# A change to a kernel

A Trainium2 kernel in raw Bass. Each change is traced through the code before it is run; then its result is given, and at the end why.

## The inputs

From the reference program:

~~~python
D_MODEL = 1024
BATCH = 1
SEQ = 512
DEPTH = 1
GLA_HEADS = 4
GLA_DK = 128
GLA_DV = 256
GLA_GATE_RANK = 16
GLA_TAU = 16.0
GLA_CHUNK = 64
NSA_HEADS = 8
NSA_GROUPS = 2
NSA_REP = NSA_HEADS // NSA_GROUPS
NSA_DH = 64
NSA_CMP_LEN = 32
NSA_CMP_STRIDE = 16
NSA_SLC_LEN = 64
NSA_N_SEL = 16
NSA_WINDOW = 512
NSA_Q_BLOCK = 128
D_FF = 2816
RMS_EPS = 1e-6
NEG = -1e30
GLA_QK_W = GLA_HEADS * GLA_DK
GLA_V_W = GLA_HEADS * GLA_DV
NSA_Q_W = NSA_HEADS * NSA_DH
NSA_KV_W = NSA_GROUPS * NSA_DH
NSA_GATE_W = NSA_HEADS * 3
IN_SPLITS = (GLA_QK_W, GLA_QK_W, GLA_V_W, GLA_V_W, GLA_GATE_RANK,
             NSA_Q_W, NSA_KV_W, NSA_KV_W, NSA_KV_W, NSA_KV_W, NSA_KV_W, NSA_KV_W,
             NSA_GATE_W, D_MODEL, D_MODEL)
IN_WIDTH = 4 * GLA_QK_W // 2 + 2 * GLA_V_W + GLA_GATE_RANK + NSA_Q_W + 6 * NSA_KV_W + NSA_GATE_W + 2 * D_MODEL
CHUNK = 64
MIX_WIDTH = D_MODEL
CONV_A_WIDTH = D_MODEL // 4
CONV_A_K = 3
CONV_B_WIDTH = D_MODEL // 4
CONV_B_K = 31
SB_HEAD_DIM = 64
def setup_inputs(seed=0):
    out = dict(first_inputs(seed))
    for name, value in second_inputs(seed + 1).items():
        if name != "x":
            out[name + "_2"] = value
    return out
def setup_inputs(seed=0):
    import zlib
    import numpy as np
    out = dict(_drawn_inputs(seed))
    spreads = {}
    factors = {'nsa_cmp_pe_k': 8.0,
     'g_attn_2': 4.689,
     'b_conv_b_2': 64.0,
     'ln_b_g_2': 64.0,
     'ln_b_b_2': 64.0,
     'g_ffn_2': 24.55,
     'g_final_2': 8.075}
    for name, (base, spread) in spreads.items():
        noise = np.random.default_rng([zlib.crc32(name.encode()), seed]).standard_normal(out[name].shape)
        drawn = base * np.exp(spread * noise) if base else spread * noise
        out[name] = jnp.asarray(drawn.astype(out[name].dtype))
    for name, factor in factors.items():
        out[name] = (out[name] * factor).astype(out[name].dtype)
    return out
~~~

## The kernel

This version passes the check below. Parts that the changes do not touch are left out, as marked.

~~~python
from collections import defaultdict
from contextlib import ExitStack
import numpy as np
import concourse.bass as bass
from concourse import mybir
F32 = mybir.dt.float32
F32R = mybir.dt.float32r
U32 = mybir.dt.uint32
ALU = mybir.AluOpType
ACT = mybir.ActivationFunctionType
AXX = mybir.AxisListType.X
P = 128
S = 512
D = 1024
TT = S // P
KD = D // P
# ... lines 17 to 19 left out
GLA_H, DK, DV, RANK, TAU, CHUNK = 4, 128, 256, 16, 16.0, 64
NCH = S // CHUNK
NH, NG, DH = 8, 2, 64
# ... lines 23 to 26 left out
CW, KA, KB = 256, 3, 31
# ... lines 28 to 34 left out
AHEAD = 4
# ... lines 36 to 42 left out
CH = 1024
def cols(start, n):
# ... lines 45 to 53 left out
FFN1_GROUPS = groups_of(D_FF // P, [6, 6, 6, 4])
FFN2_GROUPS = groups_of(D_FF2 // P, [6, 6, 5, 5, 5, 5])
def catalogue():
    out = defaultdict(list)
    def by_column(layer, w, c, nk=KD):
        here = CH // nk
        for a in range(0, len(c), here):
            out[layer].append((layer, w, 0, nk, c[a:a + here]))
    def by_row(layer, w, c, row0, nk):
        here = CH // len(c)
        for a in range(0, nk, here):
            out[layer].append((layer, w, row0 + a * P, min(here, nk - a), c))
# ... lines 66 to 85 left out
    for t0, nt in FFN1_GROUPS:
# ... lines 87 to 98 left out
    for t0, nt in FFN2_GROUPS:
# ... lines 100 to 102 left out
CHUNKS = []
# ... lines 104 to 118 left out
def constants():
# ... lines 120 to 131 left out
    key = np.arange(S)[None, :] - (S - P)
# ... lines 133 to 141 left out
    put("q_scale", DH ** -0.5 / SLOPES[head])
    put("slopes", SLOPES)
    put("minus_slopes", -SLOPES)
# ... lines 145 to 151 stand in the diff
w_lo_pool lin_done lin_act lin_dve squares sumsq rstd_ln rstd scaled_dve scaled_act turned h_hi_made h_lo_made
load_alpha zeroed alpha_done gate_dve gate_act attn_raw attn_made kd_turned kd_rows_made upd_done state_made o_raw
o_squared o_sumsq o_rs o_normed r_sig og_made gate_exp gate_d load_w1k load_w1v load_pek load_pev load_w2k load_w2v
v4_zero win_made hid_raw hid_exp hid_made cmp_kv kc_made v4_made pc_zero cmp_raw cmp_dve cmp_exp pc_turned pc_t_made
cmp_o key_raw key_max key_exp key_w p_scaled_dve p_scaled_act p_turned pt_made pv_done on_hi_made on_lo_made mg_sig
og_hi_made og_lo_dve og_lo_pool mn_sig mixed mx_hi mx_lo_dve mx_lo_pool load_x1 load_gain resid f_hi_made f_lo_made
# ... lines 158 to 165 left out
        self.sem = {name: outer.enter_context(nc.semaphore(name)) for name in SEMAPHORES}
        self.banks = [outer.enter_context(nc.psum_tensor(f"bank{i}", [P, 512], F32)) for i in range(8)]
        self.tile_bank, self.core_bank = {}, {}
        self.tile_of, self.act_count, self.dve_count = {}, [], []
# ... lines 170 to 190 left out
        self.stat = place("stat", self.end, [2, 5, TT])
        self.junk = place("junk", self.end, [512])
        self.h_hi = place("h_hi", self.end, [KD, S], F32R)
        self.h_lo = place("h_lo", self.end, [KD, S], F32R)
# ... lines 195 to 240 left out
        self.gain_row = place("gain_row", self.end, [D])
        at = self.end
        self.acc = place("acc", at, [TT, D])
# ... lines 244 to 271 left out
HALVES = [slice(0, 512), slice(512, 1024)]
SB_WIDTHS = [S - P * j for j in range(TT)]
SB_UNITS = [[(2, 0), (3, SB_WIDTHS[2])], [(1, 0)], [(0, 0)]]
SB_UNIT_WIDTH = [sum(SB_WIDTHS[j] for j, _ in u) for u in SB_UNITS]
SB_UNIT_START = [sum(SB_UNIT_WIDTH[:n]) for n in range(len(SB_UNITS))]
SB_START = {j: SB_UNIT_START[n] + c for n, u in enumerate(SB_UNITS) for j, c in u}
SB_TOTAL = sum(SB_WIDTHS)
KEY_UNITS = [(i, b, g) for i in range(TT) for b in range(2) for g in range(NG)]
KEY_BEFORE = [sum(KEY_UNITS[v][0] + 1 for v in range(u)) for u in range(len(KEY_UNITS) + 1)]
def unit_of(i, b, g):
# ... lines 282 to 287 stand in the diff
            pass
class Order:
    def __init__(self, k, queue=None):
        self.k, self.nc, self.queue, self.covered = k, k and k.nc, queue, {}
        self.used = self.t = self.split = 0
        self.freed, self.h_from, self.last_up = {}, ("norm", 0), None
        self.cat_order, self.guests = [], set()
    def wait_ge(self, name, value):
        if self.covered.get(name, 0) < value:
            self.covered[name] = value
            self.queue.wait_ge(self.k.sem[name], value)
    def tile(self, *key):
        return self.k.tile_of[key]
# ... lines 301 to 315 left out
    def next_chunk(self, layer):
        n = self.used
        self.used += 1
        assert CHUNKS[n][0] == layer, (CHUNKS[n][0], layer)
        return n
    def by_column(self, layer, evacuate, n_tiles, src="h", nk=KD, width=P, f0=0):
        f = 0
        while f < n_tiles:
            n = self.next_chunk(layer)
            here = len(CHUNKS[n][4]) // width
            for w in range(here):
                t = self.t
                self.t += 1
                self.column_tile(t, (evacuate.__name__, f0 + f), n, w, nk, width, src)
                evacuate(f0 + f, t)
                if w == here - 1:
                    self.freed[n] = t
# ... lines 333 to 357 stand in the diff
            order.sort(key=lambda step: step[1])
        for n, i in order:
            if n not in held:
                held[n] = [self.next_chunk(layer)]
                while sum(CHUNKS[c][3] for c in held[n]) < nk:
                    held[n].append(self.next_chunk(layer))
# ... lines 364 to 388 stand in the diff
            self.first_load(n)
# ... lines 390 to 395 stand in the diff
        self.nsa_phase()
        self.merge_phase()
        self.out_begin()
        self.guests.add("up 1")
        finish(self.by_row("out", self.ow_out, KD, tile_by_tile=True))
        self.ffn(1, FFN1_GROUPS, self.up1, self.down1_out)
        self.second_mixers()
        self.guests.add("up 2")
        finish(self.by_row("out 2", self.ow2_out, KD, tile_by_tile=True))
# ... lines 405 to 440 left out
        for n, _ in enumerate(self.by_row("gla v", self.gv_out, KD)):
# ... lines 442 to 452 left out
    def compression_phase(self):
# ... lines 454 to 469 left out
        late = late_fills()
        for n, _ in enumerate(compression()):
# ... lines 472 to 517 left out
        for n, _ in enumerate(core()):
# ... lines 519 to 534 left out
        self.h_from = ("mixed",)
    def up1(self, g, t0, nt):
        for j in range(2 * t0 if g else AHEAD, 2 * (t0 + nt)):
            yield from self.by_column("up 1", self.up_out if j % 2 else self.gate_out, 1, f0=j // 2)
    def up2(self, g, t0, nt):
        done = 0 if g else AHEAD
        yield from self.by_column("up 2", self.ff_out, nt - done, f0=t0 + done)
    def ffn(self, layer, groups, up, down_out):
        self.ffn_begin(layer)
        if layer == 1:
# ... lines 545 to 551 stand in the diff
            else:
                self.last_up = self.t
# ... lines 554 to 561 stand in the diff
            yield
            self.sb_logs(h, n)
            yield
    def stick(self, h):
# ... lines 566 to 576 left out
    def second_mixers(self):
# ... lines 578 to 584 left out
        def norm_b():
            for step in range(5):
                self.norm_b_step(step)
                if step == 4:
                    self.cats_made += [2, 3]
# ... lines 590 to 598 stand in the diff
            next(tiles_qk)
            for _ in range(3):
                next(on_vector, None)
        def rest():
            for _ in range(2):
                yield next(tiles_qk)
            yield from self.by_column("ac ah 2", self.ac_out, 2)
            yield from self.by_column("ac ah 2", self.ah_out, 2)
            for _ in range(2):
# ... lines 608 to 643 left out
        self.h_from = ("cat",)
# ... lines 645 to 662 left out
    def mg_out(self, f, t): pass
    def mn_out(self, f, t): pass
    def pg_out(self, f, t): pass
    def pn_out(self, f, t): pass
    def ow_out(self, n, i, t):
        if n == 1:
            self.turn_behind(1, i, t)
    def gate_out(self, f, t): pass
    def up_out(self, f, t): pass
# ... lines 672 to 678 stand in the diff
    def qk2_out(self, f, t): pass
    def ac_out(self, f, t): pass
    def ah_out(self, f, t): pass
    def ab_out(self, f, t):
        self.cats_made.append(f)
    def ow2_out(self, n, i, t):
        if n == 1:
            self.turn_behind(3, i, t)
class Listing(Order):
    def __init__(self):
        super().__init__(None)
        self.layers = catalogue()
    def next_chunk(self, layer):
        CHUNKS.append(self.layers[layer].pop(0))
# ... lines 693 to 698 stand in the diff
GUESTS = {n: (layer, m) for layer in ("up 1", "up 2")
          for m, n in enumerate([n for n, c in enumerate(CHUNKS) if c[0] == layer][:AHEAD])}
REGULAR = [n for n in range(len(CHUNKS)) if n not in GUESTS]
SLOT = {n: r % NW for r, n in enumerate(REGULAR)}
BEFORE = {n: REGULAR[r - NW] for r, n in enumerate(REGULAR) if r >= NW}
ON_POOL = [n % 5 == 0 for n in range(len(CHUNKS))]
LO_COUNT = [sum(ON_POOL[m] == ON_POOL[n] for m in range(n + 1)) for n in range(len(CHUNKS))]
class Tally(Order):
    def count(self, key):
        self.k.tile_of[key] = len(self.k.act_count)
        for letter, counts in (("A", self.k.act_count), ("D", self.k.dve_count)):
            before = max((c for c in counts if c), default=0)
# ... lines 711 to 718 stand in the diff
class SyncProgram(Order):
    def load(self, name, to, source):
        self.nc.sync.dma_start(to, source).then_inc(self.k.sem[name], 16)
# ... lines 722 to 739 left out
    def load_w1_k(self):
        self.wait_ge("lin_dve", self.by_dve("qk_out", 2 * GLA_H - 1))
# ... lines 742 to 756 left out
        self.load("load_x1", k.x1[:, :, :], self.x_rows())
        self.gain("norm_mix_post", k.T["norm_mix_post"][0])
    def gain(self, name, source):
# ... lines 760 to 766 stand in the diff
        self.wait_ge("on_lo_made", 2 * TT)
        self.load("load_wa", k.C("cmp_dist")[:, 0:2 * KA], k.T["taps_a"])
        self.load("load_wb", k.C("cmp_mask")[:, 0:2 * KB], k.T["taps_b"])
# ... lines 770 to 772 left out
    def down2_out(self, g, n, i, t):
        if n == 1 and g == len(FFN2_GROUPS) - 1:
            rows = self.k.out.rearrange("a (i p) d -> (a p) i d", p=P)
            for half in range(2):
                self.wait_ge("fin", 2 * i + half + 1)
# ... lines 778 to 780 left out
class TensorProgram(Order):
# ... lines 782 to 799 left out
        bank = self.take("linear", ("tile", t), *ends)
# ... lines 801 to 803 left out
    def input_of(self, src):
        k = self.k
        if src == "h":
            return k.h_hi, k.h_lo
        if src == "og":
            return k.og_hi, k.og_lo
        if src == "on":
# ... lines 811 to 820 stand in the diff
                self.wait_ge("cat_lo", self.cat_order.index(j) + 1)
        elif src == "og":
            self.wait_ge("og_lo_dve" if j % 2 else "og_lo_pool", j // 2 + 1)
        elif src == "on":
            self.wait_ge("on_lo_made", 2 * TT)
        else:
            _, layer, t0, _ = src
            self.wait_ge("f_lo_made", (layer - 1) * (D_FF // P) + t0 + j + 1)
    def column_tile(self, t, key, n, w, nk, width, src):
        c = len(CHUNKS[n][4])
        hi, lo = (a[:, 0:nk * c].rearrange("p (k c) -> p k c", k=nk) for a in self.k.halves_of(n))
        in_hi, in_lo = self.input_of(src)
        o = self.take_linear(t)[0:width, :]
        cols = slice(w * width, (w + 1) * width)
        for j in range(nk):
            self.input_ready(src, j)
            self.chunk_ready(n)
            self.nc.tensor.matmul(o, hi[:, j, cols], in_hi[:, j, :], start=(j == 0), stop=False)
# ... lines 839 to 860 stand in the diff
        c = len(CHUNKS[held[0]][4])
        in_hi, in_lo = self.input_of(src)
        o = self.take_linear(t)[:, 0:c]
        rows = slice(P * i, P * i + P)
        for j in range(nk):
# ... lines 866 to 872 stand in the diff
            done = self.nc.tensor.matmul(o, in_hi[:, j, rows], lo, start=False, stop=(j == nk - 1))
        done.then_inc(self.k.sem["lin_done"], 1)
    def setup(self):
        self.wait_ge("got_con", 16)
    def turn(self, stage, i):
        k = self.k
        rows = [k.x0, k.acc, k.acc, k.acc][stage][:, i, :]
        q = TT * stage + i
        for half in range(2):
            bank = self.take("core", ("turn", stage, i, half), ("h_lo_made", KD * q + 4 * half + 4))
            self.wait_ge("scaled_dve", q + 1)
            self.wait_ge("scaled_act", q + 1)
            for j in range(4):
                m = self.nc.tensor.transpose(bank[:, P * j:P * j + P], rows[:, P * (4 * half + j):P * (4 * half + j + 1)],
                                             k.C("ident"))
            m.then_inc(k.sem["turned"], 1)
    def gla_gate_in(self, h):
        k = self.k
        bank = self.take("core", ("gate", h), ("gate_dve", 5 * h + 1))
        self.wait_ge("load_alpha", 16)
        self.wait_ge("lin_act", self.by_act("ga_out", 0))
        self.nc.tensor.matmul(bank[:, :], k.w_alpha[0:RANK, DK * h:DK * (h + 1)], k.a_low[0:RANK, :], start=True,
                              stop=True).then_inc(k.sem["alpha_done"], 1)
    def gla_attn(self, h):
        k = self.k
        qkd = k.qkd[:, h % 2, :, :]
        bank = self.take("core", ("attn", h), ("attn_made", h + 1))
        self.wait_ge("lin_dve", self.by_dve("qk_out", 2 * h + 1))
# ... lines 901 to 906 left out
        bank = self.take("core", ("kd", h), ("kd_rows_made", h + 1))
# ... lines 908 to 910 left out
    def gla_update(self, h, g):
        k = self.k
        last = [[3, 4], [7, 6]][g]
        pair = [self.take("core", ("update", h, g, b), ("state_made", 7 * h + last[b])) for b in range(2)]
        self.wait_ge("kd_rows_made", h + 1)
        self.wait_ge("lin_act", self.by_act("gv_out", 1, TT - 1))
# ... lines 917 to 923 left out
        bank = self.take("core", ("o", h, j), ("o_normed", 2 * h + j + 1))
# ... lines 925 to 937 left out
        bank = self.take("core", ("o_sumsq", h), ("o_rs", 2 * h + 1))
# ... lines 939 to 955 left out
        bank = self.take("core", ("cmp", x), ends)
# ... lines 957 to 965 left out
    def cmp_score(self, i):
        k = self.k
        self.wait_ge("kc_made", 1)
        self.wait_ge("lin_act", self.by_act("nq_out", REP - 1))
        for g in range(NG):
            bank = self.take("score", ("cmp_score", i, g), ("cmp_dve", 10 * i + g + 1))
            rows = slice(DH * g, DH * g + DH)
# ... lines 973 to 979 left out
        bank = self.take("turns", ("pc", i), ("pc_t_made", i + 1))
# ... lines 981 to 985 left out
    def cmp_value(self, i):
# ... lines 987 to 989 left out
        self.wait_ge("lin_act", self.by_act("nv_out", 0, TT - 1))
# ... lines 991 to 995 left out
    def key_score(self, u, j):
        k = self.k
        i, b, g = KEY_UNITS[u]
        rows = slice(DH * g, DH * g + DH)
        bank = self.take("score", ("score", u, j), ("key_max", 8 * u + 2 * j + 1))
        self.wait_ge("lin_act", self.by_act("nk_out", b))
# ... lines 1002 to 1006 left out
        bank = self.take("turns", ("turned", at), ("pt_made", at + 1))
# ... lines 1008 to 1029 left out
    def norm_b_step(self, step):
# ... lines 1031 to 1033 left out
        if step == 0:
            bank = self.take("linear", ("norm_b", 0), ("nb_dve", 2))
            self.wait_ge("conv_b", 2 * KB)
            of = [k.cat[:, 2 + f, :] for f in range(2)]
        else:
            bank = self.take("linear", ("norm_b", 1), ("nb_act", 3))
            self.wait_ge("nb_act", 2)
            of = [k.gb[:, f, 0:S] for f in range(2)]
# ... lines 1042 to 1044 left out
    def sb_scores(self, h, n):
        k = self.k
        f, r = h // 2, DH * (h % 2)
        bank = self.take("z", ("z", h, n), ("a_made", 3 * h + n + 1))
        self.wait_ge("lin_act", self.by_act("qk2_out", 2 * f + 1))
# ... lines 1050 to 1055 left out
        bank = k.banks[k.core_bank["z", h, n]]
# ... lines 1057 to 1068 left out
    def sb_values(self, h, n):
# ... lines 1070 to 1076 left out
        self.wait_ge("lin_act", self.by_act("v2_out", 0, TT - 1))
        self.wait_ge("a_made", 3 * h + n + 1)
        for j, _ in SB_UNITS[n]:
# ... lines 1080 to 1083 left out
class ScalarProgram(Order):
    def act(self, out, in_, function, **how):
        return self.nc.scalar.activation(out, in_, function, **how)
    def exp_ln_tables(self):
        self.nc.scalar.preload_act_table_set("natural_log_exp_and_others")
    def bank(self, *key):
        return self.k.banks[self.k.core_bank[key]]
    def setup(self):
# ... lines 1092 to 1097 left out
        self.act(k.block_r[:, :], k.C("block"), ACT.Copy).then_inc(k.sem["consts_r"], 1)
        self.wait_ge("got_vec", 16)
        self.squares = 0
    def split_chunk(self, n, size, free):
# ... lines 1102 to 1111 left out
        self.act(k.halves_of(n)[0][:, 0:size], k.w_raw[:, n % NRAW, 0:size], ACT.Copy).then_inc(k.sem["w_hi"], 1)
    def square(self, which, i, n, source):
# ... lines 1114 to 1116 left out
        self.act(k.junk[:, :], source, ACT.Square, accum_out=k.stat[:, which, n, i:i + 1]).then_inc(k.sem["squares"], 1)
    def x0_squares(self, i):
        self.wait_ge(f"x0_load{i}", 16)
        for n in range(2):
            self.square(1, i, n, self.k.x0[:, i, HALVES[n]])
    def rstd(self, which, i, index):
        k = self.k
        total, log, out = (k.stat[:, which, n, i:i + 1] for n in (2, 3, 4))
        self.wait_ge("sumsq", index + 1)
        self.act(log, total, ACT.Ln, bias=k.C("eps")[:, 0:1], scale=1.0 / D).then_inc(k.sem["rstd_ln"], 1)
        self.wait_ge("rstd_ln", index + 1)
        self.act(out, log, ACT.Exp, scale=-0.5).then_inc(k.sem["rstd"], 1)
    def residual(self, stage, i, t):
# ... lines 1130 to 1136 stand in the diff
        to, rows = [(k.x0, k.x0), (k.acc, k.x1), (k.acc, k.x1), (k.acc, k.x1)][stage]
        index = rstd_index(stage, i)
        self.rstd(1, i, index)
        self.wait_ge("rstd", index + 1)
        self.act(to[:, i, HALVES[1]], rows[:, i, HALVES[1]], ACT.Copy,
                 scale=k.stat[:, 1, 4, i:i + 1]).then_inc(k.sem["scaled_act"], 1)
        self.h_free = [None, t, self.last_up, t][stage]
    def turn(self, stage, i):
        k = self.k
        gain = ["norm_mix_pre", "norm_ffn_pre", "g_attn_2", "g_ffn_2"][stage]
        q = TT * stage + i
        for half in range(2):
            bank = self.bank("turn", stage, i, half)
            self.wait_ge("turned", 2 * q + half + 1)
            if stage in (1, 3):
                self.wait_ge("lin_done", self.tile("ow_out" if stage == 1 else "ow2_out", 1, i) + 1)
            if stage == 2:
                self.wait_ge("lin_done", self.last_up)
            for j in range(4):
                f = 4 * half + j
                self.act(k.h_hi[:, f, P * i:P * i + P], bank[:, P * j:P * j + P], ACT.Copy,
                         scale=k.V(gain, f)).then_inc(k.sem["h_hi_made"], 1)
    def copy_out(self, to, t, **how):
# ... lines 1160 to 1162 left out
        self.act(to, source[:, 0:S], ACT.Copy, **how).then_inc(k.sem["lin_act"], 1)
    def sigmoid(self, to, t, signal, index):
        k = self.k
        self.wait_ge("lin_done", t + 1)
        self.act(to, self.bank("tile", t)[:, :], ACT.Exp, scale=-1.0).then_inc(k.sem["lin_act"], 1)
        self.wait_ge("lin_act", k.act_count[t])
        self.act(to, to, ACT.Ln, bias=1.0).then_inc(k.sem[signal], 1)
        self.wait_ge(signal, 2 * index + 1)
        self.act(to, to, ACT.Exp, scale=-1.0).then_inc(k.sem[signal], 1)
# ... lines 1172 to 1175 left out
    def nv_out(self, n, i, t):
# ... lines 1177 to 1179 left out
        self.act(k.nsa_g[:, i, :], o[:, 2 * P:2 * P + 24], ACT.Exp, scale=-1.0).then_inc(k.sem["gate_exp"], 1)
        self.act(k.nsa_v[:, i, :], o[:, 0:2 * P], ACT.Copy).then_inc(k.sem["lin_act"], 1)
# ... lines 1182 to 1190 left out
    def nq_out(self, f, t):
        self.wait_ge("hid_raw", 1)
        self.copy_out(self.k.nsa_q[:, f, :], t, scale=self.k.C("q_scale")[:, f:f + 1])
    def mg_out(self, f, t):
        self.sigmoid(self.k.mix_gates[:, f, :], t, "mg_sig", f)
    def mn_out(self, f, t):
        self.wait_ge("mixed", f - 1 if f > 1 else 0)
        self.sigmoid(self.k.nsa_gates[:, f % 2, :], t, "mn_sig", f)
    def ow_out(self, n, i, t):
        k = self.k
# ... lines 1201 to 1207 stand in the diff
        self.wait_ge("f_lo_made", f - 1 if f > 1 else 0)
        self.wait_ge("lin_done", t + 1)
        self.act(k.ft[:, f % 2, :], self.bank("tile", t)[:, :], ACT.Silu).then_inc(k.sem["lin_act"], 1)
    def f_high(self, f, g, groups, down):
        k = self.k
        at = f - groups[g][0] - (D_FF // P if down == "down2_out" else 0)
        if g > 1:
            self.wait_ge("lin_done", self.tile(down, g - 2, 1, TT - 1) + 1)
        self.act(k.f_hi[:, g % 2, at, :], k.ft[:, f % 2, :], ACT.Copy).then_inc(k.sem["f_hi_made"], 1)
    def up_out(self, f, t):
        g = group_of(FFN1_GROUPS, f)
        self.wait_ge("lin_dve", self.k.dve_count[t])
        self.f_high(f, g, FFN1_GROUPS, "down1_out")
    def ff_out(self, f, t):
# ... lines 1222 to 1226 left out
        self.act(k.ft[:, at % 2, :], self.bank("tile", t)[:, :], ACT.Relu).then_inc(k.sem["lin_act"], 1)
        self.wait_ge("f_squared", f + 1)
        self.f_high(at, g, FFN2_GROUPS, "down2_out")
    def down1_out(self, g, n, i, t):
        if g == len(FFN1_GROUPS) - 1:
            self.wait_ge("lin_dve", self.k.dve_count[t])
            self.square(0, i, n, self.k.acc[:, i, HALVES[n]])
        super().down1_out(g, n, i, t)
    def down2_out(self, g, n, i, t):
        if g == len(FFN2_GROUPS) - 1:
            self.wait_ge("lin_dve", self.k.dve_count[t])
# ... lines 1238 to 1240 left out
    def v2_out(self, n, i, t):
# ... lines 1242 to 1251 left out
    def glu_out(self, f, t):
# ... lines 1253 to 1259 left out
    def ow2_out(self, n, i, t):
        self.wait_ge("lin_dve", self.k.dve_count[t])
# ... lines 1262 to 1270 left out
    def gla_gate_exp(self, h):
# ... lines 1272 to 1275 left out
        self.act(k.gs[:, 3, :], b, ACT.Exp, scale=1 / TAU).then_inc(k.sem["gate_act"], 1)
        self.act(k.gs[:, 4, :], b, ACT.Exp, scale=-1 / TAU).then_inc(k.sem["gate_act"], 1)
        if h > 1:
            self.wait_ge("state_made", 7 * (h - 1))
        self.act(k.decay[:, h % 2, :], b_last.squeeze(), ACT.Exp, scale=1 / TAU).then_inc(k.sem["gate_act"], 1)
        self.wait_ge("gate_dve", 5 * h + 5)
        self.act(e, e, ACT.Exp, scale=1 / TAU).then_inc(k.sem["gate_act"], 1)
    def gla_kd(self, h):
# ... lines 1284 to 1286 left out
        self.act(k.kd_rows[:, :, :].rearrange("p a c -> p (a c)"), self.bank("kd", h)[:, :],
                 ACT.Copy).then_inc(k.sem["kd_rows_made"], 1)
# ... lines 1289 to 1292 left out
    def gla_norm(self, h):
# ... lines 1294 to 1296 left out
        self.act(rs, self.bank("o_sumsq", h)[:, :], ACT.Ln, bias=k.C("eps")[:, 0:1],
                 scale=1.0 / DV).then_inc(k.sem["o_rs"], 1)
        self.wait_ge("o_rs", 2 * h + 1)
        self.act(rs, rs, ACT.Exp, scale=-0.5).then_inc(k.sem["o_rs"], 1)
    def cmp_silu(self, x):
# ... lines 1302 to 1304 left out
        self.act(k.hid[:, 0, 0:NCMP], self.bank("hid", x)[:, 0:NCMP], ACT.Exp,
                 scale=-1.0).then_inc(k.sem["hid_exp"], 1)
# ... lines 1307 to 1317 left out
        self.act(p, p, ACT.Exp, scale=float(SLOPES[REP * g + j]), bias=k.sc[:, 0, c0 + REP + j:c0 + REP + j + 1],
                 accum_out=k.sc[:, 1, c0 + j:c0 + j + 1]).then_inc(k.sem["key_exp"], 1)
    def key_weigh(self, u):
# ... lines 1321 to 1323 left out
        for j in SCALED_BY_ACT:
            p = k.probs[:, u % 2, j, 0:P * (i + 1)]
            self.act(p, p, ACT.Copy, scale=k.sc[:, 2, 8 * (u % 2) + j:8 * (u % 2) + j + 1]).then_inc(
                k.sem["p_scaled_act"], 1)
    def key_turn(self, u, kb):
# ... lines 1329 to 1333 left out
        self.act(k.probs_t[:, at % 3, :], self.bank("turned", at)[:, :], ACT.Copy).then_inc(k.sem["pt_made"], 1)
    def nsa_out(self, i):
        k = self.k
        self.wait_ge("pv_done", KEY_BEFORE[4 * i + 4])
        for g in range(NG):
            rows = slice(DH * g, DH * g + DH)
            o = self.bank("nsa_o", i, g)[0:DH, :].rearrange("p (f q) -> p f q", f=REP)
            self.act(k.on_hi[rows, :, P * i:P * i + P], o, ACT.Copy).then_inc(k.sem["on_hi_made"], 1)
    def og_split(self, f):
# ... lines 1343 to 1345 left out
        self.act(k.og_hi[:, f, :], k.o_gla[:, f, :], ACT.Copy).then_inc(k.sem["og_hi_made"], 1)
    def mixed_split(self, f, t):
# ... lines 1348 to 1350 left out
        self.act(k.h_hi[:, f, :], k.o_gla[:, f, :], ACT.Copy).then_inc(k.sem["mx_hi"], 1)
    def norm_b_step(self, step):
# ... lines 1353 to 1359 left out
        if step == 2:
            self.wait_ge("nb_pe", 2)
            self.act(scratch[0], self.bank("norm_b", 1)[:, :], ACT.Ln, bias=k.C("eps")[:, 1:2],
                     scale=1.0 / CW).then_inc(k.sem["nb_act"], 1)
            self.wait_ge("nb_act", 3)
            self.act(scratch[0], scratch[0], ACT.Exp, scale=-0.5).then_inc(k.sem["nb_act"], 1)
# ... lines 1366 to 1369 left out
    def sb_scores(self, h, n):
# ... lines 1371 to 1384 left out
        self.act(t, t, ACT.Exp, scale=-1.0).then_inc(k.sem["sp_act"], 1)
# ... lines 1386 to 1395 left out
    def sb_out(self, h):
        k = self.k
        self.wait_ge("vals", 3 * h + 3)
        self.act(k.cat[:, 4 + h // 2, :], k.banks[1][:, :], ACT.Copy).then_inc(k.sem["cat_o"], 1)
    def cat_split(self, f, count, t):
        k = self.k
        if f < 2:
            self.wait_ge("lin_dve", self.by_dve("ab_out", f))
# ... lines 1404 to 1408 left out
        self.act(k.h_hi[:, f, :], k.cat[:, f, :], ACT.Copy).then_inc(k.sem["cat_hi"], 1)
class VectorProgram(Order):
    def bank(self, *key):
        return self.k.banks[self.k.core_bank[key]]
# ... lines 1413 to 1417 left out
    def split_chunk(self, n, size, free):
        k = self.k
        if not ON_POOL[n]:
            hi, lo = (half[:, 0:size] for half in k.halves_of(n))
# ... lines 1422 to 1429 left out
    def residual(self, stage, i, t):
        if stage not in (1, 2):
            return
        k = self.k
        index = rstd_index(stage, i, 0)
        self.rstd(0, i, index)
# ... lines 1436 to 1451 stand in the diff
        to, rows = [(k.x0, k.x0), (k.acc, k.x1), (k.acc, k.x1), (k.acc, k.x1)][stage]
        index = rstd_index(stage, i)
        self.rstd(1, i, index)
        self.wait_ge("rstd", index + 1)
        self.nc.vector.tensor_scalar(to[:, i, HALVES[0]], rows[:, i, HALVES[0]], k.stat[:, 1, 4, i:i + 1], None,
                                     ALU.mult).then_inc(k.sem["scaled_dve"], 1)
    def turn(self, stage, i):
        k = self.k
        gain = ["norm_mix_pre", "norm_ffn_pre", "g_attn_2", "g_ffn_2"][stage]
        q = TT * stage + i
        for half in range(2):
            bank = self.bank("turn", stage, i, half)
            self.wait_ge("h_hi_made", KD * q + 4 * half + 4)
            for j in range(4):
                f = 4 * half + j
                at = (slice(None), f, slice(P * i, P * i + P))
                self.nc.vector.scalar_tensor_tensor(k.h_lo[at], bank[:, P * j:P * j + P], k.V(gain, f),
                                                    k.h_hi[at].bitcast(F32), ALU.mult,
                                                    ALU.subtract).then_inc(k.sem["h_lo_made"], 1)
    def gla_gate_in(self, h):
# ... lines 1472 to 1474 left out
        if h:
            self.wait_ge("lin_dve", self.by_dve("qk_out", 2 * h - 1))
# ... lines 1477 to 1479 left out
        self.nc.vector.scalar_tensor_tensor(e, x, -1.0, x, ALU.mult, ALU.min).then_inc(k.sem["gate_dve"], 1)
    def gla_gate_sum(self, h):
# ... lines 1482 to 1489 left out
        self.nc.vector.tensor_tensor_scan(b, k.reset[:, :], x, 0.0, ALU.mult, ALU.add).then_inc(k.sem["gate_dve"], 1)
# ... lines 1491 to 1493 left out
    def qk_out(self, f, t):
# ... lines 1495 to 1500 left out
        if f % 2 == 0:
            if h > 1:
                self.wait_ge("o_normed", 2 * (h - 1))
            self.nc.vector.scalar_tensor_tensor(qkd[:, 0, :], o, DK ** -0.5, k.gs[:, 3, :], ALU.mult,
                                                ALU.mult).then_inc(k.sem["lin_dve"], 1)
        else:
            self.tt(qkd[:, 1, :], o, k.gs[:, 4, :], ALU.mult)
            self.tt(qkd[:, 2, :], o, k.gs[:, 1, :], ALU.mult).then_inc(k.sem["lin_dve"], 1)
# ... lines 1509 to 1530 left out
    def gla_norm(self, h):
        k = self.k
        self.wait_ge("o_rs", 2 * h + 2)
        for j in range(2):
            self.nc.vector.scalar_tensor_tensor(k.o_gla[:, 2 * h + j, :], self.bank("o", h, j)[:, :],
                                                k.V("gla_norm_g", j), k.qkd[:, h % 2, 0, :], ALU.mult,
                                                ALU.mult).then_inc(k.sem["o_normed"], 1)
# ... lines 1538 to 1544 left out
    def gr_out(self, f, t):
# ... lines 1546 to 1548 left out
        self.tt(r, r, self.bank("tile", t)[:, :], ALU.mult).then_inc(k.sem["lin_dve"], 1)
    def pg_out(self, f, t):
# ... lines 1551 to 1554 left out
        self.tt(k.o_gla[:, f, :], self.bank("tile", t)[:, :], k.mix_gates[:, f, :], ALU.mult).then_inc(
            k.sem["lin_dve"], 1)
    def pn_out(self, f, t):
# ... lines 1558 to 1561 left out
        self.tt(g, self.bank("tile", t)[:, :], g, ALU.mult).then_inc(k.sem["lin_dve"], 1)
        self.wait_ge("lin_dve", k.dve_count[t])
        self.tt(k.o_gla[:, f, :], k.o_gla[:, f, :], g, ALU.add).then_inc(k.sem["mixed"], 1)
    def f_low(self, f, g, t0):
        k = self.k
        hi = k.f_hi[:, g % 2, f - t0, :]
        self.wait_ge("f_hi_made", f + 1)
        self.tt(k.f_lo[:, g % 2, f - t0, :], k.ft[:, f % 2, :], hi.bitcast(F32), ALU.subtract).then_inc(
            k.sem["f_lo_made"], 1)
    def up_out(self, f, t):
# ... lines 1572 to 1575 left out
        self.wait_ge("lin_act", k.act_count[t - 1])
        self.tt(s, s, self.bank("tile", t)[:, :], ALU.mult).then_inc(k.sem["lin_dve"], 1)
        self.f_low(f, g, FFN1_GROUPS[g][0])
    def ff_out(self, f, t):
# ... lines 1580 to 1583 left out
        self.wait_ge("lin_act", k.act_count[t])
        self.tt(s, s, s, ALU.mult).then_inc(k.sem["f_squared"], 1)
        self.f_low(at, g, D_FF // P + FFN2_GROUPS[g][0])
    def down1_out(self, g, n, i, t):
        k = self.k
        a = k.acc[:, i, HALVES[n]]
        o = self.bank("tile", t)[:, :]
        self.wait_ge("lin_done", t + 1)
        if g == 0:
            self.nc.vector.tensor_copy(a, o).then_inc(k.sem["lin_dve"], 1)
        else:
            self.wait_ge("lin_dve", self.by_dve("down1_out", g - 1, n, i))
            self.tt(a, a, o, ALU.add).then_inc(k.sem["lin_dve"], 1)
        super().down1_out(g, n, i, t)
    def down2_out(self, g, n, i, t):
# ... lines 1599 to 1601 left out
        if g:
            self.wait_ge("lin_dve", self.by_dve("down2_out", g - 1, n, i))
        self.tt(x, x, self.bank("tile", t)[:, :], ALU.add).then_inc(k.sem["lin_dve"], 1)
        if n == 1 and g == len(FFN2_GROUPS) - 1:
# ... lines 1606 to 1609 left out
            for half in HALVES:
                self.nc.vector.scalar_tensor_tensor(k.acc[:, i, half], k.x1[:, i, half], k.stat[:, 1, 4, i:i + 1],
                                                    k.gain_row[:, half], ALU.mult, ALU.mult).then_inc(k.sem["fin"], 1)
    def glu_out(self, f, t):
# ... lines 1614 to 1641 left out
        for half in range(2):
# ... lines 1643 to 1657 left out
        bank = self.bank("cmp", x)
# ... lines 1659 to 1677 left out
    def cmp_softmax(self, i):
        k = self.k
        made = k.sem["cmp_dve"]
# ... lines 1681 to 1737 left out
    def nsa_out(self, i):
        k = self.k
        for g in range(NG):
            rows = slice(DH * g, DH * g + DH)
# ... lines 1742 to 1796 left out
    def sb_logs(self, h, n):
# ... lines 1798 to 1800 left out
        made = k.sem["sp_dve"]
        before = SP_HEAD * h + SP_BEFORE[n]
# ... lines 1803 to 1808 left out
        hi, lo = k.sp_hi[:, h % 2, own], k.sp_lo[:, h % 2, own]
# ... lines 1810 to 1820 left out
class PoolProgram(Order):
    def setup(self):
        self.wait_ge("got_con", 16)
    def split_chunk(self, n, size, free):
        k = self.k
        if ON_POOL[n]:
            hi, lo = (half[:, 0:size] for half in k.halves_of(n))
# ... lines 1828 to 1869 left out
    return next(g for g, (t0, nt) in enumerate(groups) if t0 <= f < t0 + nt)
def program(nc, T, wstream, vectors, consts, out):
    with ExitStack() as outer:
# ... lines 1873 to 1876 left out
        def _(e):
            TensorProgram(k, e).run()
        @block.scalar
        def _(e):
            ScalarProgram(k, e).run()
        @block.vector
        def _(e):
            VectorProgram(k, e).run()
        @block.gpsimd
        def _(e):
            PoolProgram(k, e).run()
        @block.sync
        def _(e):
# ... lines 1890 to 1899 left out
    for _, name, row0, nk, c in plan():
# ... lines 1901 to 1935 left out
~~~

## The check

Each version is built for the chip and then run in the instruction-level simulator with its race detector on. The run must end, and the outputs must be finite and agree with the reference within bounds. A version can fail by a data race, a semaphore race, a deadlock, NaN or inf, wrong values, a read of memory that it has not written, or a refusal by the build. The simulator fills memory that was never written with NaN and refuses most reads of bytes that still belong to an earlier tile.

## Change 1, to the kernel above

~~~diff
--- before.py
+++ after.py
@@ -145,7 +145,7 @@
     return out
 NW, NRAW = 8, 3
 READ_BY = dict(ga_out="A", gv_out="A", qk_out="D", nv_out="A", cv_out="A", gr_out="AD", nk_out="A", nq_out="A",
-               mg_out="A", mn_out="A", pg_out="D", pn_out="D", ow_out="A", gate_out="A", up_out="D", down1_out="D",
+               mg_out="A", mn_out="A", pg_out="D", pn_out="D", ow_out="D", gate_out="A", up_out="D", down1_out="D",
                glu_out="A", v2_out="A", qk2_out="A", ac_out="A", ah_out="D", ab_out="D", ow2_out="D", ff_out="A",
                down2_out="D")
 SEMAPHORES = """got_con got_vec consts_r x0_load0 x0_load1 x0_load2 x0_load3 raw_load0 raw_load1 raw_load2 w_hi w_lo_dve
@@ -282,6 +282,8 @@
     return (i * 2 + b) * NG + g
 def rstd_index(stage, i, which=1):
     return [i, TT + 2 * i + which, 3 * TT + 2 * i + which, 5 * TT + i, 6 * TT + i][stage]
+def residual_count(stage, i, n):
+    return 2 * i + n + 1 if stage == 1 else 2 * TT + 4 * i + 2 * n + 2
 def finish(*steps):
     for s in steps:
         for _ in s:
@@ -333,25 +335,24 @@
                 self.bring(PACE)
                 f += 1
                 yield
-    def in_halves(self, layer, stage, tiles):
-        held, n, w, here = [], None, 0, 0
+    def first_halves(self, layer, stage, tiles):
+        self.held = []
         for evacuate, f in tiles:
-            if w == here:
-                n, w = self.next_chunk(layer), 0
-                here = len(CHUNKS[n][4]) // P
-            held.append((self.t, evacuate, f, n, w, w == here - 1))
-            self.column_half(self.t, (evacuate.__name__, f), n, w, 0, stage)
-            self.t += 1
-            w += 1
+            n = self.next_chunk(layer)
+            self.held.append((evacuate, f, n))
+            self.column_half((evacuate.__name__, f), n, 0, stage)
+            yield
+    def second_halves(self, stage):
         self.turn(stage, TT - 1)
         self.h_from = ("norm", stage)
-        for t, evacuate, f, n, w, last in held:
-            self.column_half(t, (evacuate.__name__, f), n, w, 1, stage)
+        for evacuate, f, n in self.held:
+            t = self.t
+            self.t += 1
+            self.column_half((evacuate.__name__, f), n, 1, stage)
             evacuate(f, t)
-            if last:
-                self.freed[n] = t
+            self.freed[n] = t
             self.bring(PACE)
-    def by_row(self, layer, evacuate, nk, src="h", halves=(0, 1), tile_by_tile=False, tag=()):
+    def by_row(self, layer, evacuate, nk, src="h", halves=(0, 1), tile_by_tile=False, tag=(), late=()):
         held = {}
         order = [(n, i) for n in halves for i in range(TT)]
         if tile_by_tile:
@@ -364,25 +365,20 @@
             t = self.t
             self.t += 1
             self.row_tile(t, (evacuate.__name__, *tag, n, i), held[n], i, nk, src)
-            evacuate(*tag, n, i, t)
+            if i not in late:
+                evacuate(*tag, n, i, t)
             if i == TT - 1:
                 for c in held[n]:
                     self.freed[c] = t
             self.bring(PACE)
             yield
     def turn_behind(self, stage, i, t):
-        if i == TT - 1:
-            self.residual(stage, i, t)
-            self.turn(stage, i - 1)
-            self.scale(stage, i, t)
-            if stage == 0:
-                self.turn(stage, i)
-                self.h_from = ("norm", stage)
-            return
-        if i:
+        if 0 < i < TT - 1:
             self.turn(stage, i - 1)
         self.residual(stage, i, t)
         self.scale(stage, i, t)
+        if i == TT - 1:
+            self.turn(stage, i - 1)
     def run(self):
         self.setup()
         for n in range(NRAW):
@@ -390,6 +386,8 @@
         for i in range(TT):
             self.x0_squares(i)
             self.turn_behind(0, i, None)
+        self.turn(0, TT - 1)
+        self.h_from = ("norm", 0)
         self.bring(NW)
         self.gla_phase()
         self.compression_phase()
@@ -545,7 +543,8 @@
             first = [(self.up_out if j % 2 else self.gate_out, j // 2) for j in range(AHEAD)]
         else:
             first = [(self.ff_out, f) for f in range(AHEAD)]
-        self.in_halves(f"up {layer}", 2 * layer - 1, first)
+        finish(self.first_halves(f"up {layer}", 2 * layer - 1, first))
+        self.second_halves(2 * layer - 1)
         for g in range(len(groups) + 1):
             if g < len(groups):
                 finish(up(g, *groups[g]))
@@ -554,8 +553,12 @@
                 self.exp_ln_tables()
             if g:
                 t0, nt = groups[g - 1]
-                finish(self.by_row(f"down {layer}", down_out, nt, src=("f", layer, t0, g - 1),
-                                   tile_by_tile=(g == len(groups)), tag=(g - 1,)))
+                last = g == len(groups)
+                rows = self.by_row(f"down {layer}", down_out, nt, src=("f", layer, t0, g - 1), tile_by_tile=last,
+                                   tag=(g - 1,), late=(2, 3) if last and layer == 1 else ())
+                for n, _ in enumerate(rows):
+                    if last and layer == 1 and n in (5, 6):
+                        self.turn(2, n - 5)
     def softplus(self, h):
         for n in range(len(SB_UNITS)):
             self.sb_scores(h, n)
@@ -590,9 +593,20 @@
                     self.exp_ln_tables()
                 yield
         on_vector, norm = conv_b(), norm_b()
-        self.in_halves("glu 2", 2, [(self.glu_out, f) for f in range(4)])
-        for _ in self.by_row("v 2", self.v2_out, KD, halves=(0,)):
-            for _ in range(3):
+        glu = self.first_halves("glu 2", 2, [(self.glu_out, f) for f in range(4)])
+        rows = self.by_row("v 2", self.v2_out, KD, halves=(0,))
+        self.down1_late(2)
+        next(glu)
+        next(glu)
+        self.turn(2, 2)
+        self.down1_late(3)
+        finish(glu)
+        self.h_from = ("norm", 2)
+        next(rows)
+        next(rows)
+        self.second_halves(2)
+        for _ in rows:
+            for _ in range(6):
                 next(on_vector, None)
         tiles_qk = self.by_column("qk 2", self.qk2_out, 8)
         for _ in range(4):
@@ -672,7 +686,11 @@
     def ff_out(self, f, t): pass
     def down1_out(self, g, n, i, t):
         if n == 1 and g == len(FFN1_GROUPS) - 1:
-            self.turn_behind(2, i, t)
+            self.residual(2, i, t)
+            self.scale(2, i, t)
+    def down1_late(self, i):
+        for n in range(2):
+            self.down1_out(len(FFN1_GROUPS) - 1, n, i, self.tile("down1_out", len(FFN1_GROUPS) - 1, n, i))
     def down2_out(self, g, n, i, t): pass
     def glu_out(self, f, t): pass
     def v2_out(self, n, i, t): pass
@@ -693,6 +711,8 @@
         return len(CHUNKS) - 1
     def bring(self, most):
         pass
+    def tile(self, *key):
+        return None
 Listing().run()
 SIZES = [nk * len(c) for _, _, _, nk, c in CHUNKS]
 assert max(SIZES) <= CH
@@ -711,8 +731,8 @@
             counts.append(before + 1 if letter in READ_BY[key[0]] else None)
     def column_tile(self, t, key, *_):
         self.count(key)
-    def column_half(self, t, key, n, w, half, stage):
-        if half == 0:
+    def column_half(self, key, n, half, stage):
+        if half == 1:
             self.count(key)
     def row_tile(self, t, key, *_):
         self.count(key)
@@ -760,7 +780,7 @@
         self.load("load_gain", self.k.gain_row[:, :], source.partition_broadcast(P))
     def ffn_begin(self, layer):
         if layer == 1:
-            self.wait_ge("resid", 4 * TT)
+            self.wait_ge("resid", residual_count(1, TT - 1, 1))
             self.gain("norm_ffn_post", self.k.T["norm_ffn_post"][0])
     def second_begin(self):
         k = self.k
@@ -811,10 +831,10 @@
             return k.on_hi, k.on_lo
         _, _, _, g = src
         return k.f_hi[:, g % 2, :, :], k.f_lo[:, g % 2, :, :]
-    def input_ready(self, src, j):
+    def input_ready(self, src, j, i=TT - 1):
         if src == "h":
             if self.h_from[0] == "norm":
-                self.wait_ge("h_lo_made", TT * KD * self.h_from[1] + KD * (TT - 1) + j + 1)
+                self.wait_ge("h_lo_made", TT * KD * self.h_from[1] + KD * i + j + 1)
             elif self.h_from[0] == "mixed":
                 self.wait_ge("mx_lo_dve" if j % 2 else "mx_lo_pool", j // 2 + 1)
             else:
@@ -839,22 +859,22 @@
             self.nc.tensor.matmul(o, lo[:, j, cols], in_hi[:, j, :], start=False, stop=False)
             done = self.nc.tensor.matmul(o, hi[:, j, cols], in_lo[:, j, :], start=False, stop=(j == nk - 1))
         done.then_inc(self.k.sem["lin_done"], 1)
-    def column_half(self, t, key, n, w, half, stage):
-        k = self.k
+    def column_half(self, key, n, half, stage):
+        k = self.k
+        t = self.tile(*key)
         c = len(CHUNKS[n][4])
         hi, lo = (a[:, 0:KD * c].rearrange("p (k c) -> p k c", k=KD) for a in k.halves_of(n))
         tokens = slice(S // 2 * half, S // 2 * (half + 1))
         if half == 0:
             self.take_linear(t)
         o = k.banks[k.core_bank["tile", t]][:, tokens]
-        cols = slice(w * P, (w + 1) * P)
         newest = TT * stage + TT // 2 * (half + 1) - 1
         for j in range(KD):
             self.wait_ge("h_lo_made", KD * newest + j + 1)
             self.chunk_ready(n)
-            self.nc.tensor.matmul(o, hi[:, j, cols], k.h_hi[:, j, tokens], start=(j == 0), stop=False)
-            self.nc.tensor.matmul(o, lo[:, j, cols], k.h_hi[:, j, tokens], start=False, stop=False)
-            done = self.nc.tensor.matmul(o, hi[:, j, cols], k.h_lo[:, j, tokens], start=False, stop=(j == KD - 1))
+            self.nc.tensor.matmul(o, hi[:, j, :], k.h_hi[:, j, tokens], start=(j == 0), stop=False)
+            self.nc.tensor.matmul(o, lo[:, j, :], k.h_hi[:, j, tokens], start=False, stop=False)
+            done = self.nc.tensor.matmul(o, hi[:, j, :], k.h_lo[:, j, tokens], start=False, stop=(j == KD - 1))
         if half == 1:
             done.then_inc(k.sem["lin_done"], 1)
     def row_tile(self, t, key, held, i, nk, src):
@@ -866,7 +886,7 @@
             n = held[j // CHUNKS[held[0]][3]]
             at = j % CHUNKS[held[0]][3] * c
             hi, lo = (a[:, at:at + c] for a in self.k.halves_of(n))
-            self.input_ready(src, j)
+            self.input_ready(src, j, i)
             self.chunk_ready(n)
             self.nc.tensor.matmul(o, in_hi[:, j, rows], hi, start=(j == 0), stop=False)
             self.nc.tensor.matmul(o, in_lo[:, j, rows], hi, start=False, stop=False)
@@ -1130,7 +1150,7 @@
         if stage in (1, 2):
             self.rstd(0, i, rstd_index(stage, i, 0))
             for n in range(2):
-                self.wait_ge("resid", 4 * (TT * (stage - 1) + i) + 2 * n + 2)
+                self.wait_ge("resid", residual_count(stage, i, n))
                 self.square(1, i, n, self.k.x1[:, i, HALVES[n]])
     def scale(self, stage, i, t):
         k = self.k
@@ -1201,7 +1221,6 @@
         o = self.bank("tile", t)
         self.wait_ge("lin_done", t + 1)
         self.square(0, i, n, o[:, :])
-        self.act(k.acc[:, i, HALVES[n]], o[:, :], ACT.Copy).then_inc(k.sem["lin_act"], 1)
         super().ow_out(n, i, t)
     def gate_out(self, f, t):
         k = self.k
@@ -1436,16 +1455,17 @@
         self.wait_ge("rstd", index + 1)
         self.wait_ge("load_gain", 16 * stage)
         if stage == 1:
-            self.wait_ge("lin_act", k.act_count[t])
             self.wait_ge("load_x1", 16)
         else:
             self.wait_ge("lin_dve", k.dve_count[t])
         for n in range(2):
             a, x = k.acc[:, i, HALVES[n]], k.x1[:, i, HALVES[n]]
-            done = 4 * (TT * (stage - 1) + i) + 2 * n
-            self.nc.vector.scalar_tensor_tensor(a, a, k.stat[:, 0, 4, i:i + 1], k.gain_row[:, HALVES[n]], ALU.mult,
-                                                ALU.mult).then_inc(k.sem["resid"], 1)
-            self.wait_ge("resid", done + 1)
+            here = t - 1 + n
+            of = self.bank("tile", here)[:, :] if stage == 1 else a
+            made, done = ("lin_dve", k.dve_count[here]) if stage == 1 else ("resid", residual_count(2, i, n) - 1)
+            self.nc.vector.scalar_tensor_tensor(a, of, k.stat[:, 0, 4, i:i + 1], k.gain_row[:, HALVES[n]], ALU.mult,
+                                                ALU.mult).then_inc(k.sem[made], 1)
+            self.wait_ge(made, done)
             self.tt(x, x, a, ALU.add).then_inc(k.sem["resid"], 1)
     def scale(self, stage, i, t):
         k = self.k
~~~

### Trace

1. The hunks in order.
   - `READ_BY`: `ow_out` goes from "A" to "D", so its bank is freed by `lin_dve`.
   - `residual_count` is new: values of `resid`.
   - `in_halves` splits into `first_halves` and `second_halves`: tile numbers, linear banks, `freed`.
   - `by_row` gains `late`; `turn_behind` is rearranged; `run` adds `turn(0, 3)`.
   - `ffn`: last down 1 group evacuates i = 2, 3 late and turns stage 2 tiles 0 and 1 inside the loop.
   - `second_mixers`: new order of late evacuation, glu halves, two v 2 tiles; conv steps 3 to 6.
   - `down1_out`, `down1_late`, `Listing.tile`, and `Tally.column_half` counting at half 1.
   - `ffn_begin`: wait of 8 in place of 16.
   - `input_ready` takes `i`; `column_half` looks `t` up and drops `w`.
   - Scalar: `resid` waits renumbered; the copy of `ow_out` into `acc` removed.
   - Vector: stage 1 residual reads the PSUM bank.

2. Stage 0. Trips give: i=0 residual and scale; i=1 `turn(0,0)`, residual, scale; i=2 `turn(0,1)`, residual, scale; i=3 residual, scale, `turn(0,2)`; then `turn(0, TT - 1)`. Every tile is turned once, in order, after its scale. Closed by `self.turn(0, TT - 1)` after the loop.

3. ow_out bank freed by the Vector count alone. Does ScalarE's `self.square(0, i, n, o[:, :])` still read it then? Rows go tile by tile: (0,i), then (1,i). Both squares feed `sumsq`, ScalarE's `rstd` waits on it, and VectorE waits on `rstd` before reading either bank. So `lin_dve` at `dve_count[t-1]` or `dve_count[t]` implies both squares ended, and the two engines never read one bank together. `here = t - 1 + n` names (0,i) and (1,i), matching the count order. Closed by `self.wait_ge("rstd", index + 1)`.

4. Operands of the new instruction: `of` in PSUM, `gain_row` in SBUF, a `[P,1]` scalar in `stat`, output `acc` in SBUF. The Trainium skill's PSUM page allows VectorE one PSUM tensor input. The later add reads `a` after a wait on `lin_dve`, so the same-engine read-after-write is covered, as the VectorE page requires. `acc` overlays earlier tensors: the first writer is now VectorE, but its `rstd` wait follows ScalarE squares that waited `lin_done`, so the old order carries over. `load_x1` and `load_gain` waits remain.

5. `resid` counts. Stage 1 increments once per half: after (i,n) it is 2i+n+1; last (3,1) is 8, the value in `ffn_begin`. Stage 2 starts at 8: at (0,0) the product makes 9, the sum 10; the waits are 9 and 10. At (3,1) they are 23 and 24. ScalarE uses the same function. It waits for both sums before `scale` overwrites the second half of `acc`. The reload of the final gain row is in no printed line; whether it waits on `resid` with an old total of 32 cannot be read here.

6. Progress in stage 1: PE issues (0,i), (1,i), then `turn(1,i-1)`. Evacuating (0,i) now needs (1,i) too, so two live linear banks are needed. `first_halves` already holds `AHEAD` = 4, so the linear pool of that phase is larger. At i=3, residual and scale precede `turn(1,2)`, and PE needs only the scale of tile 2 for that turn. No cycle.

7. Up 1 halves. One chunk per tile: `here = CH // nk` is 1024/8 = 128 columns, so `hi[:, j, :]` is 128 wide. The first half waits `KD * newest` with newest = 4+1, tiles turned by `turn_behind`. The second half follows `turn(1,3)`. `lin_done` increments only at half 1, and `Tally` counts at half 1, so numbers and increments agree. gate and up stay adjacent, so `act_count[t - 1]` in `up_out` is the gate.

8. Last down 1 group, tiles 0..7 = (0,0),(1,0),(0,1),(1,1),(0,2),(1,2),(0,3),(1,3). Tiles 4..7 keep their banks. `turn(2,0)` comes after trip 5 and `turn(2,1)` after trip 6; both scales were issued at trips 1 and 3. The h buffers are overwritten after `self.wait_ge("lin_done", self.last_up)`, and down tiles read `f_hi`, not h. Late evacuation follows tile order 4,5 then 6,7, so `lin_dve` values agree with `dve_count`; no other such increment stands between.

9. Is there a bank deadlock? At the peak PE holds four glu banks and wants two for v 2: six. The pool size is in left-out lines. With six linear banks, down tiles 6 and 7 reuse those of 0 and 1, glu takes those of tiles 2, 3, 4, 5, and v 2 takes those of 6 and 7. Tile 4 and 5 banks need `down1_late(2)`, issued before glu 2 and 3. Tile 6 and 7 banks need `down1_late(3)`, issued before the rows. The placement of the two `next(glu)` and two `next(rows)` fits six exactly. A pool of four would stall at the first row, but no printed line gives four.

10. Are chunks present without `bring` in `first_halves`? The last group has 4 row blocks of 512 columns, two blocks a chunk, two chunks a half, four slots. Four others can hold glu. Trips 6 and 7 free the four and each brings more, which can supply v 2's chunks before `second_mixers`. `freed[n]` for glu is set in `second_halves`, so no slot is reused while half 1 still needs it.

11. Numbering here: `rows` consumes T and T+1 first, then `second_halves` T+2..T+5. PE completes in that order: half 0 has no increment, v 2 tiles increment, then glu half 1. `Tally` runs the same order. PE asks for glu's bank before T, but by a key already in `tile_of`. In `Listing`, `tile` returns None and the stub `down1_out` reaches no lookup.

12. Early v 2 rows: (0,0) and (0,1) read only tokens 0..127 and 128..255. `input_ready` with i=0 waits 64+j+1, i=1 waits 72+j+1: exactly `turn(2,0)` and `turn(2,1)`. h_lo is made in f order and follows h_hi. `turn(2,3)` writes other columns. v 2's destination is now written before `turn(2,3)` reads `acc`; the layout that would show an overlap is left out. Conv steps: 2 remaining trips of 6 equal 4 of 3, after glu is evacuated.

13. Engine orders around the turns. ScalarE and VectorE: late(2), `turn(2,2)`, late(3), v 2, `turn(2,3)`. PE: glu 0,1, `turn(2,2)`, glu 2,3, v 2, `turn(2,3)`. glu 0,1 need only `turn(2,1)`; `turn(2,2)` needs the scale in late(2); glu 2,3 follow it. No cycle. A second `start=True` in a bank clears bits, not data, by the PSUM page, and half 0 is already complete.

14. Weighing: counts, bank release, numbering and turn order close. What remains open is unprinted: the linear pool size, the final gain's wait, v 2's placement. The riskiest new access is VectorE's read of the ow_out banks beside ScalarE's squares, closed by the `rstd` wait. The forecast is a pass; a stall would be the likeliest failure.

Verdict before the run: it passes the check (chance of passing: 74 in 100).

### Result

The version passed the check. It also gave the right result on a Trainium2 chip.

## Why change 1 passed

A near version deadlocked:

~~~text
DeadlockException: Deadlock detected!
simulate(): machine quiescent with 76 timeline(s) still parked — deadlock:
  core 0 I-11565: parked on SemWait { wait: SyncWait { sync_type: semaphore, id: 123, ant_name: Some("h_hi_made"), wait_mode: sem_ge_imm, wait_value: Some(92), wait_reg: None }, receive_overhead_ns: 7 }
  core 0 I-12571: parked on SemWait { wait: SyncWait { sync_type: semaphore, id: 110, ant_name: Some("w_hi"), wait_mode: sem_ge_imm, wait_value: Some(151), wait_reg: None }, receive_overhead_ns: 35 }
[cut]
~~~

From that version to this one:

~~~diff
--- before.py
+++ after.py
@@ -340,13 +340,14 @@
         for evacuate, f in tiles:
             n = self.next_chunk(layer)
-            self.held.append((self.t, evacuate, f, n))
-            self.column_half(self.t, (evacuate.__name__, f), n, 0, stage)
-            self.t += 1
+            self.held.append((evacuate, f, n))
+            self.column_half((evacuate.__name__, f), n, 0, stage)
             yield
     def second_halves(self, stage):
         self.turn(stage, TT - 1)
         self.h_from = ("norm", stage)
-        for t, evacuate, f, n in self.held:
-            self.column_half(t, (evacuate.__name__, f), n, 1, stage)
+        for evacuate, f, n in self.held:
+            t = self.t
+            self.t += 1
+            self.column_half((evacuate.__name__, f), n, 1, stage)
             evacuate(f, t)
             self.freed[n] = t
@@ -731,6 +732,6 @@
     def column_tile(self, t, key, *_):
         self.count(key)
-    def column_half(self, t, key, n, half, stage):
-        if half == 0:
+    def column_half(self, key, n, half, stage):
+        if half == 1:
             self.count(key)
     def row_tile(self, t, key, *_):
@@ -859,6 +860,7 @@
             done = self.nc.tensor.matmul(o, hi[:, j, cols], in_lo[:, j, :], start=False, stop=(j == nk - 1))
         done.then_inc(self.k.sem["lin_done"], 1)
-    def column_half(self, t, key, n, half, stage):
-        k = self.k
+    def column_half(self, key, n, half, stage):
+        k = self.k
+        t = self.tile(*key)
         c = len(CHUNKS[n][4])
         hi, lo = (a[:, 0:KD * c].rearrange("p (k c) -> p k c", k=KD) for a in k.halves_of(n))
~~~

The riskiest spot is stage 2, where two `v 2` row tiles run between the two halves of four glu tiles. Where its evacuations are printed, ScalarE waits `lin_done` ≥ t+1 (the body of `v2_out` is left out, and is taken to do the same), and for a glu tile TensorE increments it only on `if half == 1:`. So numbers must follow completion order. Here they do: with T the next number, the rows take T and T+1, and `second_halves` then draws T+2 to T+5 through `t = self.t`. `Tally` counts at half 1, and TensorE finds the bank early through `t = self.tile(*key)`.

The near version numbered at half 0: glu T to T+3, rows T+4 and T+5. ScalarE's `v2_out` for the first row then wants `lin_done` ≥ T+5, but only T+2 can come before glu's second halves. Those need `turn(2, 3)`, which ScalarE issues only after `v2_out`.

The message fits. For stage 2, tile 3, q is 11, and VectorE's first wait is 8·11+4 = 92 on `h_hi_made`, the printed value. The `w_hi` ≥ 151 wait is likely a follower, since ScalarE makes `w_hi` too. ScalarE's own parked wait is not in the printed part. The rule comes from the code: a counting semaphore names a tile only if numbers follow increments.

The trace in hindsight. The forecast was right. Step 11 decided it: numbers, `Tally` and increments share one order, with glu last. Steps 6 and 13 close the turn order. Steps 9 and 10 rested on left-out lines: the six-bank pool was a fit, not a reading, and "Four others can hold glu" was a guess. The pass settles that neither stalls the run, that the reload of the final gain does not wait for a `resid` total of 32 (the new total is 24), and that the placement of `v 2`'s destination does no harm in the simulator; the chip run also gave the right result.

To carry over. When other tiles are put between the two halves of a tile whose completion is a count on a shared semaphore, check that tile numbers are drawn in the order of the increments, and that the counting pass and every engine use that same order.
